# A change to a kernel

A Trainium2 kernel in raw Bass. Each change is traced through the code before it is run; then its result is given, and at the end why.

## The inputs

From the reference program:

~~~python
D_MODEL = 2048
BATCH = 1
SEQ = 256
DEPTH = 1
D_MIX = D_MODEL
D_LRU = D_MIX // 2
D_RWKV = D_MIX - D_LRU
LRU_HEADS = 8
LRU_HEAD_DIM = D_LRU // LRU_HEADS
CONV_WIDTH = 4
LRU_C = 8.0
RWKV_HEAD_DIM = 64
RWKV_HEADS = D_RWKV // RWKV_HEAD_DIM
DECAY_LORA = 64
AAA_LORA = 64
GATE_LORA = 160
RWKV_COLS = 3 * D_RWKV + DECAY_LORA + AAA_LORA + GATE_LORA
IN_COLS = 2 * D_LRU + RWKV_COLS
PEER_HEADS = 8
PEER_NKEYS = 128
PEER_EXPERTS = PEER_NKEYS * PEER_NKEYS
PEER_DQ = 256
PEER_DHALF = PEER_DQ // 2
PEER_TOPK = 16
PEER_BLOCK = 128
NORM_EPS = 1e-6
GN_EPS = 64e-5
kernel_name = "hybrid_rglru_rwkv7_peer"
~~~

The reference program's inputs, by name, type and shape:

~~~text
x: float32 [1, 256, 2048]
norm1_g: float32 [1, 2048]
w_in: float32 [1, 2048, 5408]
conv_w: float32 [1, 4, 1024]
conv_b: float32 [1, 1024]
lru_wa: float32 [1, 8, 128, 128]
lru_ba: float32 [1, 1024]
lru_wi: float32 [1, 8, 128, 128]
lru_bi: float32 [1, 1024]
lru_lambda: float32 [1, 1024]
rwkv_mu: float32 [1, 3360]
rwkv_w0: float32 [1, 1024]
rwkv_w2: float32 [1, 64, 1024]
rwkv_a0: float32 [1, 1024]
rwkv_a2: float32 [1, 64, 1024]
rwkv_g2: float32 [1, 160, 1024]
rwkv_k_k: float32 [1, 1024]
rwkv_k_a: float32 [1, 1024]
rwkv_r_k: float32 [1, 16, 64]
rwkv_lnx_w: float32 [1, 1024]
rwkv_lnx_b: float32 [1, 1024]
w_out: float32 [1, 2048, 2048]
norm2_g: float32 [1, 2048]
peer_wq: float32 [1, 2048, 2048]
peer_keys: float32 [1, 8, 2, 128, 128]
peer_u: float32 [1, 16384, 2048]
peer_v: float32 [1, 16384, 2048]
normf_g: float32 [2048]
~~~

## The kernel

This version passes the check below. Parts that the changes do not touch are left out, as marked.

~~~python
from contextlib import ExitStack
import numpy as np
import concourse.bass as bass
from concourse import mybir
F32 = mybir.dt.float32
F32R = mybir.dt.float32r
U32 = mybir.dt.uint32
BF16 = mybir.dt.bfloat16
ALU = mybir.AluOpType
ACT = mybir.ActivationFunctionType
AX_X = mybir.AxisListType.X
P = 128
SEQ = 256
NT2 = SEQ // P
D = 2048
KC = D // P
PIECE = 1024
# ... lines 18 to 22 left out
NKEY = 128
HEADS = 8
TOPK = 16
NR = 5
# ... lines 27 to 30 left out
COLS = {}
# ... lines 32 to 50 left out
N_U = NKEY
N_V = NKEY
N_QUAD = NKEY // 4
T_OUT = N_IN
T_Q = T_OUT + N_OUT
T_U = T_Q + N_Q
T_V = T_U + N_U
N_MASK = 10
TOPK_TILE = 96
ROOM = [{0, 1, 2, 3, 4, 6, 7, 8, 9}] * 3 + [{2, 3, 4, 6, 7, 8, 9}]
# ... lines 61 to 69 stand in the diff
BC_TOK = 8
# ... lines 71 to 77 stand in the diff
SHIFTED = [t for t, (kind, _) in enumerate(ORDER) if kind in ("lora", "r", "k", "v")]
MU = {t: {"r": 0, "k": CT, "v": 2 * CT, "lora": 3 * CT}[ORDER[t][0]] + ORDER[t][1] for t in SHIFTED}
MARKS = [range(9, 18), range(18, 27), range(27, 36), range(36, N_IN)]
RWKV_JOBS = ["zw", "za", "gate", "ss", "kb", "bsum", "vt", "bt", "kt",
             "m1_0", "m1_1", "m3_0", "m3_1", "m2_0", "m2_1"]
for _lv in range(1, 6):
    RWKV_JOBS += [f"y{_lv}_0", f"y{_lv}_1"]
    for _half in range(2):
        RWKV_JOBS += [f"{_kind}{_lv}_{_half}" for _kind in (("t", "tt") if _lv < 5 else ("tt",))]
# ... lines 87 to 124 left out
    for (name, i), (bank, _) in PLAN.items():
# ... lines 126 to 130 left out
def hybrid_layer_kernel(nc, a, out):
    ctx = ExitStack()
    with ctx:
        sems = {}
        def sem(name):
            if name not in sems:
                sems[name] = ctx.enter_context(nc.semaphore(name))
            return sems[name]
        base = [16512]
        def at(name, shape, dt, offset):
            return nc.alloc_sbuf_tensor_at(name, shape, dt, offset=offset)
# ... lines 142 to 146 left out
        raw_at = base[0]
# ... lines 148 to 164 left out
        ARENA = (base[0] + 31) // 32 * 32
        ARENA_F = 32768
        end = ARENA + 4 * ARENA_F
        identb = at("identb", [P, P], BF16, end)
        assert end + 256 <= nc.sbuf_usable_end, (end, nc.sbuf_usable_end)
        def ar(name, first, shape, dt=F32):
            assert first + int(np.prod(shape[1:])) * (2 if dt == BF16 else 4) // 4 <= ARENA_F, name
            return at(name, shape, dt, ARENA + 4 * first)
# ... lines 173 to 236 left out
        x2 = ar("x2", 0, [P, NT2, D])
        x2_sq = ar("x2_sq", 4096, [P, 8, 512])
        keysT = ar("keysT", 20480, [P, 2 * HEADS, NKEY])
        TK = TOPK_TILE * SEQ
# ... lines 241 to 251 left out
        sel = ar("sel", TK + 2560, [P, NT2, 3, HEADS * TOPK])
        sm = ar("sm", TK + 3328, [P, NT2, HEADS])
        sub = ar("sub", TK + 4096, [P, NT2, 2 * HEADS, P])
        oneh = ar("oneh", TK + 4096, [P, HEADS * TOPK, TOPK])
        jrow = ar("jrow", TK + 3584, [P, NT2, PICKS], BF16)
# ... lines 257 to 265 stand in the diff
        oneJT = [at(f"oneJT{i}", [P, TOK4, P], F32, raw_at + 65536 + 2048 * i) for i in range(2)]
        slots = [(2 * T_V - back) % NR for back in (5, 4)]
        first_jt = [at(f"first_jt{i}", [P, TOK4, P], F32, raw_at + 4096 * slots[1] + 2048 * i)
                    for i in range(2)]
        first_i = [at(f"first_i{i}", [P, TOK4, P], BF16, raw_at + 4096 * slots[0] + 1024 * i)
                   for i in range(N_FIRST)]
        jcast = [at(f"jcast{i}", [P, BC_TOK, P], BF16,
# ... lines 273 to 286 stand in the diff
        oneJ_dram = nc.dram_tensor("oneJ_spill", (N_TOK4, P, TOK4 * P), F32, kind="Internal").ap()
        oneI_dram = nc.dram_tensor("oneI_spill", (N_TOK4, P, TOK4 * P), BF16, kind="Internal").ap()
        def pick_bank(g):
            return ps[:, (0, 1, 5)[g % 3]]
        def gate_bank(g):
            return ps[:, 2 + g % 3]
        def one_i(g):
            return first_i[g] if g < N_FIRST else oneI[g % N_ONEI]
        def one_jt(g):
# ... lines 296 to 302 stand in the diff
        def wait_jcast(eng, g):
            c = g * TOK4 // BC_TOK
            eng.wait_ge(sem(f"jcast_in{c % N_CAST}"), 16 * (c // N_CAST + 1))
        def cast_tokens(g):
            return jcast[g * TOK4 // BC_TOK % N_CAST][:, TOK4 * g % BC_TOK:TOK4 * g % BC_TOK + TOK4]
        def sum_bank(t):
            return ps[:, 6 + t]
        full = [sem(f"bank_full{i}") for i in range(8)]
        free = [sem(f"bank_free{i}") for i in range(8)]
        raw_in = [sem(f"raw_in{i}") for i in range(NR)]
        hi_done, lo_done, mm_done = sem("hi_done"), sem("lo_done"), sem("mm_done")
        block = ctx.enter_context(nc.Block())
        def col(name, i=0, n=1):
            first = COLS[name][0] + i
# ... lines 317 to 319 left out
        rs, ssq, sd = scal[:, 0:2], scal[:, 2:4], scal[:, 4:6]
        hw0, ha0, hba, hbi, nsp = (scal[:, 6 + 8 * i:14 + 8 * i] for i in range(5))
        eps_c, gneps_c, ssq8 = scal[:, 46:47], scal[:, 47:48], scal[:, 48:56]
# ... lines 323 to 329 left out
        def wait_full(eng, name, i):
            b, n = PLAN[name, i]
            if name == "tile":
                eng.wait_ge(mm_done, 2 * i + 2)
            else:
                eng.wait_ge(full[b], FULLS[name, i])
        def wait_free(eng, name, i):
            b, n = PLAN[name, i]
            if n:
                eng.wait_ge(free[b], n)
        def wait_read(eng, name, i):
            b, n = PLAN[name, i]
            eng.wait_ge(free[b], n + 1)
        def wait_raw(eng, n, it=0, step=2 * NR):
            eng.wait_ge(raw_in[n % NR], it * (16 * step // NR) + 16 * (n // NR + 1))
        def wait_slot(eng, n, it=0, step=2 * NR):
            eng.wait_ge(mm_done, it * step + (n - NR + 1))
# ... lines 347 to 352 left out
        def _(sync):
            xv = a["x"].rearrange("o (t p) d -> p (o t) d", p=P)
            for t in range(NT2):
                for q in range(2):
                    part = slice(PIECE * q, PIECE * q + PIECE)
                    sync.dma_start(x_sb[:, t, part], xv[:, t, part]).then_inc(sem(f"x_in{t}_{q}"), 16)
# ... lines 359 to 361 left out
            def load(n, src):
                if n >= NR:
                    sync.wait_ge(mm_done, n - NR + 1)
                sync.dma_start(raw[n % NR][:, :], src).then_inc(raw_in[n % NR], 16)
# ... lines 366 to 378 left out
            def load_v(k):
                i, half = k // 2, k % 2
                cols_v = slice(PIECE * half, PIECE * half + N_V_COLS[half])
                sync.wait_ge(mm_done, 2 * T_V + max(k - 2 * V_RAWS + 1, 0))
                sync.dma_start(vraw[i % V_RAWS][:, cols_v], a["peer_v"][i, :, cols_v]).then_inc(
                    sem(f"v_in{k % (2 * V_RAWS)}"), 16)
# ... lines 385 to 391 stand in the diff
                sync.dma_start(oneI[g % N_ONEI][:, :, :].rearrange("p t i -> p (t i)"),
                               oneI_dram[g]).then_inc(sem(f"oneI_in{g % N_ONEI}"), 16)
            def load_one_j(g):
                if g >= N_ONEJ:
                    sync.wait_ge(sem("gates_made"), g - N_ONEJ + 1)
                sync.dma_start(oneJ[g % N_ONEJ][:, :, :].rearrange("p t j -> p (t j)"),
                               oneJ_dram[g]).then_inc(sem(f"oneJ_in{g % N_ONEJ}"), 16)
            for i in range(3):
                sync.wait_ge(sem(f"oneJ_out{i}"), 16 * ((N_TOK4 - i + 2) // 3))
            for i in range(2):
                sync.wait_ge(sem(f"oneI_out{i}"), 16 * (N_TOK4 // 2))
            sync.wait_ge(mm_done, 2 * T_V - 4)
# ... lines 404 to 436 stand in the diff
                pool.dma_start(masks[rows, :, :], a["consts"][rows, 3 * P:m_end].rearrange(
# ... lines 438 to 443 stand in the diff
                sem("wai_in"), 16)
            pool.dma_start(iota[:, :], a["consts"][:, P:2 * P]).then_inc(sem("iota_in"), 16)
            pool.wait_ge(sem("yR_lo"), GROUPS)
            pool.dma_start(x2[:, :, :], a["x"].rearrange("o (t p) d -> p (o t) d", p=P)).then_inc(
# ... lines 448 to 451 left out
            pool.dma_start(x2_dram, x2[:, :, :].rearrange("p t d -> p (t d)")).then_inc(
# ... lines 453 to 457 left out
            for g in range(N_TOK4):
# ... lines 459 to 462 left out
                pool.dma_start(oneI_dram[g], madeI[g % 2][:, :, :].rearrange("p t i -> p (t i)")).then_inc(
                    sem(f"oneI_out{g % 2}"), 16)
            def cast_rows(c):
                if c < N_CAST:
                    pool.wait_ge(mm_done, 2 * T_V - 4 + c // 2)
# ... lines 468 to 474 left out
            def scaled(g):
                pool.wait_ge(sem("w_done"), g // 4 + 1)
                if g >= 2:
                    pool.wait_ge(sem("gates_made"), g - 1)
                wait_one_i(pool, g)
                nc.gpsimd.tensor_tensor(
# ... lines 481 to 498 stand in the diff
            for c in range(N_CAST):
                cast_rows(c)
            for s in range(1, N_TOK4 + 7):
                if s % 2 and N_CAST <= (s + 7) // 2 < N_BC:
# ... lines 503 to 522 stand in the diff
                ins.then_inc(sem(name), 1)
                act.wait_ge(sem(name), value)
            def hi_piece(n, it=0, step=2 * NR):
                wait_raw(act, n, it, step)
                if n >= NR:
                    wait_slot(act, n, it, step)
                nc.scalar.activation(hi[n % NR][:, :], raw[n % NR][:, :], ACT.Copy).then_inc(hi_done, 1)
            def norm_root(i):
# ... lines 531 to 540 stand in the diff
                for j in range(8):
                    wait_full(act, job, j)
                    for c in range(2):
                        ins = nc.scalar.activation(hT_hi[:, 2 * j + c], bank(job, j)[
                            :, c * SEQ:(c + 1) * SEQ], ACT.Copy, scale=col(gain, 2 * j + c))
                    ins.then_inc(sem(f"{job}_hi"), 1)
            act.wait_ge(sem("consts_done"), 1)
            nc.scalar.activation(scal[:, 63:64], eps_c, ACT.Sqrt)
            for t in range(NT2):
                act.wait_ge(sem(f"x_in{t}_1"), 16)
# ... lines 551 to 559 stand in the diff
            turned_hi("x1", "g1")
            def result(t):
                kind, c = ORDER[t]
                wait_full(act, "tile", t)
                pb = bank("tile", t)[:, 0:SEQ]
                if kind == "xb":
                    if c:
                        act.wait_ge(sem("conv_done"), c)
                    nc.scalar.activation(xpad[:, 3:3 + SEQ], pb, ACT.Copy).then_inc(freed("tile", t), 1)
# ... lines 569 to 571 left out
                else:
# ... lines 573 to 575 left out
                    nc.scalar.activation(mshift[q % 2][:, 1:1 + SEQ], pb, ACT.Copy,
                                         scale=col("mu", MU[t])).then_inc(sem("mu_done"), 1)
# ... lines 578 to 582 left out
            for t in range(9):
                tile(t)
                if t == 3:
# ... lines 586 to 588 left out
                    nc.scalar.activation(lora[:, 1:3], lora[:, 1:3], ACT.Tanh, scale=0.5).then_inc(
                        sem("lora_act"), 1)
                if t == 6:
                    act.wait_ge(sem("lam_abs"), 1)
                    nc.scalar.activation(sp[1], sp[0], ACT.Exp, scale=-1.0).then_inc(sem("lam_exp"), 1)
                    act.wait_ge(sem("lam_u"), 1)
                    nc.scalar.activation(sp[3], sp[2], ACT.Ln).then_inc(sem("lam_ln"), 1)
            for g in range(GROUPS):
# ... lines 597 to 645 left out
                for c in range(4):
                    rows = slice(64 * (c % 2), 64 * (c % 2) + 64)
                    wait_full(act, f"r{c}", g)
                    nc.scalar.activation(Rm[rows, :, :].rearrange("p a b -> p (a b)"),
                                         bank(f"r{c}", g)[rows, 0:256], ACT.Copy).then_inc(
                        freed(f"r{c}", g), 1)
                    m(6 + c)
                    if c % 2:
                        act.wait_ge(sem("gvar_done"), 2 * g + c // 2 + 1)
                        nc.scalar.activation(gsd[:, c // 2], gvar[:, c // 2], ACT.Sqrt, scale=1.0 / 64,
                                             bias=gneps_c).then_inc(sem("gsd_done"), 1)
# ... lines 657 to 659 left out
                nc.scalar.activation(yR_hi[:, 2 * g:2 * g + 2, :], yT[:, :, :], ACT.Copy).then_inc(
# ... lines 661 to 667 left out
            for c in range(CT):
                wait_full(act, "lru", c)
                nc.scalar.activation(lr[:, c], bank("lru", c)[:, 0:SEQ], ACT.Tanh, scale=0.5,
                                     bias=hba[:, c:c + 1])
                nc.scalar.activation(li[:, c], bank("lru", c)[:, SEQ:2 * SEQ], ACT.Tanh, scale=0.5,
                                     bias=hbi[:, c:c + 1]).then_inc(freed("lru", c), 1)
            hi_out(4, 4)
            for c in range(CT):
                wait_read(act, "lru", c)
                ins = nc.scalar.activation(la[:, c], lr[:, c], ACT.Exp, scale=nsp[:, c:c + 1],
                                           bias=nsp[:, c:c + 1])
            ins.then_inc(sem("la_done"), 1)
            hi_out(5, 5)
            for c in range(CT):
                ins = nc.scalar.activation(lt[:, c], lr[:, c], ACT.Tanh, scale=psp[:, c:c + 1],
                                           bias=psp[:, c:c + 1])
# ... lines 684 to 686 left out
            nc.scalar.activation(lt[:, :, :], lt[:, :, :], ACT.Sqrt).then_inc(sem("om_root"), 1)
            hi_out(7, 12)
            act.wait_ge(sem("yL_f32"), 1)
# ... lines 690 to 696 stand in the diff
                wait_full(act, "sub", t)
                nc.scalar.activation(sub[:, :, t, :], bank("sub", t)[:, 0:2 * P].rearrange(
                    "p (a b) -> p a b", a=2), ACT.Copy).then_inc(freed("sub", t), 1)
            for t in range(N_Q):
# ... lines 701 to 705 left out
                nc.scalar.activation(qT[t % 2][:, :], bank("tile", T_Q + t)[:, 0:SEQ], ACT.Copy).then_inc(
# ... lines 707 to 710 left out
            def scores_in(i):
                wait_full(act, "tile", T_U + i)
                nc.scalar.activation(Zq[:, i // 4, :, i % 4], bank("tile", T_U + i)[:, 0:SEQ],
                                     ACT.Copy).then_inc(sem("z_in"), 1)
            for i in range(N_U):
# ... lines 716 to 718 left out
                if i == 4 * 30:
                    for q in range(3):
                        act.wait_ge(sem(f"oneJ_out{q}"), 16 * ((N_TOK4 - q + 2) // 3))
                    for q in range(2):
                        act.wait_ge(sem(f"oneI_out{q}"), 16 * (N_TOK4 // 2))
# ... lines 724 to 726 left out
                if i:
                    scores_in(i - 1)
# ... lines 729 to 731 left out
                        sem("best_exp"), 1)
                if i == U_FIRST:
                    for q in range(3):
# ... lines 735 to 741 stand in the diff
                act.wait_ge(sem(f"v_in{k % (2 * V_RAWS)}"), 16 * (k // (2 * V_RAWS) + 1))
                act.wait_ge(mm_done, 2 * T_V + max(k - 2 * V_HIS + 1, 0))
                nc.scalar.activation(vhi[i % V_HIS][:, cols_v], vraw[i % V_RAWS][:, cols_v],
                                     ACT.Copy).then_inc(hi_done, 1)
            def one_hot_jt(g):
                wait_jcast(act, g)
                if g < 2:
                    act.wait_ge(mm_done, 2 * T_V - 3)
                else:
                    act.wait_ge(sem("picks_out"), g - 1)
                nc.scalar.activation(one_jt(g)[:, :, :], cast_tokens(g), ACT.Abs, bias=minus_p).then_inc(
                    sem("far_made"), 1)
                act.wait_ge(sem("far_made"), g // 2 + 1)
                nc.scalar.activation(one_jt(g)[:, :, :], one_jt(g)[:, :, :], ACT.Relu, scale=-1.0,
                                     bias=one_c).then_inc(sem("oneJT_made1"), 1)
            def gates_in(g):
                act.wait_ge(sem("gates_made"), g + 1)
                nc.scalar.activation(
                    Zq[:, :, TOK4 * g:TOK4 * g + TOK4, :].rearrange(
                        "p q t k -> p q (t k)").rearrange("p q (k t) -> p q k t", k=4),
                    gate_bank(g).rearrange("p (t q k) -> p q k t", t=TOK4, k=4), ACT.Copy).then_inc(
                    sem("gates_placed"), 1)
            def weights_turned(t):
                act.wait_ge(sem("wT_out"), t + 1)
# ... lines 766 to 773 stand in the diff
                    act.wait_ge(sem("picks_summed"), 4 * b + 4)
                    nc.scalar.activation(wgt[:, 16 * b:16 * b + 16], wgt[:, 16 * b:16 * b + 16],
# ... lines 776 to 785 stand in the diff
                nc.scalar.activation(
                    a_hi[q % 2][:, part, :].rearrange("p k (g t) -> p k g t", t=TOK4),
                    Zq[:, q].rearrange("p t k -> p (t k)").rearrange(
                        "p (g k t) -> p k g t", k=4, t=TOK4)[:, part], ACT.Copy).then_inc(
                    sem("ahi_done"), 1)
            act.wait_ge(sem("gates_made"), N_TOK4)
            act.wait_ge(sem("gates_placed"), N_TOK4)
            for k in range(4):
                act_hi(0, slice(k, k + 1))
# ... lines 795 to 797 left out
            for k in range(2 * V_HIS, 2 * N_V):
                v_hi(k)
                done = k - 2 * V_HIS
# ... lines 801 to 808 stand in the diff
            V = nc.vector
            def link(ins):
                chain[0] += 1
                ins.then_inc(sem("dve_chain"), 1)
                dve.wait_ge(sem("dve_chain"), chain[0])
            def mark(ins, name, value):
                ins.then_inc(sem(name), 1)
                dve.wait_ge(sem(name), value)
# ... lines 817 to 819 left out
            def lo_piece(n, it=0, step=2 * NR):
                dve.wait_ge(hi_done, it * step + (n + 1))
                V.tensor_tensor(lo[n % NR][:, :], raw[n % NR][:, :], hi[n % NR][:, :].bitcast(F32),
                                ALU.subtract).then_inc(lo_done, 1)
            def ts(o, i, s1, s2, op0, op1=None):
                return V.tensor_scalar(o, i, s1, s2, op0, op1) if op1 is not None else \
                    V.tensor_scalar(o, i, s1, None, op0)
            def stt(o, i0, s, i1, op0, op1):
                return V.scalar_tensor_tensor(out=o, in0=i0, scalar=s, in1=i1, op0=op0, op1=op1)
            def diagonals(i):
                dve.wait_ge(sem("sd_done"), i)
                link(V.reciprocal(rs, sd))
                for t in range(NT2):
                    ts(diag[t][:, :], ident[:, :], rs[:, t:t + 1], None, ALU.mult).then_inc(
                        sem("diag_done"), 1)
            def sum_squares(i):
                dve.wait_ge(sem("squares_done"), 8 * i)
                V.tensor_reduce(ssq, ssq8.rearrange("p (t j) -> p t j", t=NT2), AX_X,
                                ALU.add).then_inc(sem("ssq_done"), 1)
# ... lines 839 to 850 left out
            mark(V.memset(eps_c, EPS), "consts_done", 1)
            for t in range(NT2):
                dve.wait_ge(sem(f"x_in{t}_0"), 16)
                link(V.tensor_tensor_reduce(
                    out=x_sq[:, t, 0:PIECE], in0=x_sb[:, t, 0:PIECE], in1=x_sb[:, t, 0:PIECE], scale=1.0,
# ... lines 856 to 863 stand in the diff
                ts(diag[t][:, :], ident[:, :], rs[:, t:t + 1], None, ALU.mult).then_inc(
                    sem("diag_done"), 1)
            dve.wait_ge(sem("cols_in"), 16)
# ... lines 867 to 869 left out
            for dst, name in ((hw0, "w0"), (ha0, "a0"), (hba, "ba"), (hbi, "bi")):
                ts(dst, colr(name), 0.5, None, ALU.mult)
# ... lines 872 to 1084 left out
            for q, (t, j) in enumerate(SUM_ORDER):
                dve.wait_ge(mm_done, 2 * T_Q - 1 + q // 4)
                xs = x2[:, t, j * 512:(j + 1) * 512]
# ... lines 1088 to 1092 left out
            def z_add(i):
                dve.wait_ge(sem("z_in"), i + 1)
                V.tensor_tensor(Zq[:, i // 4, :, i % 4], bank("tile", T_U + i)[:, SEQ:2 * SEQ],
                                Zq[:, i // 4, :, i % 4], ALU.add).then_inc(freed("tile", T_U + i), 1)
# ... lines 1097 to 1109 left out
            def head_steps(h, t):
# ... lines 1111 to 1113 left out
                def sums():
# ... lines 1115 to 1143 left out
            steps.append(lambda: dve.sem_inc(sem("best_sub"), 1))
            for t in range(NT2):
                for p in range(2):
# ... lines 1147 to 1157 left out
                            ALU.mult))
                    def total(t=t, p=p):
                        link(V.tensor_reduce(sel[:, t, p], oneh[:, :, :], AX_X, ALU.add))
# ... lines 1161 to 1169 stand in the diff
            def softmax():
                dve.wait_ge(sem("best_exp"), 1)
                for t in range(NT2):
                    link(V.tensor_reduce(sm[:, t], best[:, t], AX_X, ALU.add))
                    link(V.reciprocal(sm[:, t], sm[:, t]))
                    link(V.tensor_tensor(
                        sel[:, t, 2].rearrange("p (h k) -> p h k", h=HEADS), best[:, t],
                        sm[:, t].unsqueeze(2).broadcast_to([P, HEADS, TOPK]), ALU.mult))
                dve.sem_inc(sem("sel_done"), 1)
# ... lines 1179 to 1204 left out
            for n in range(last, 2 * T_V):
# ... lines 1206 to 1208 left out
                    for i in range(3):
                        wait_read(dve, "idx", i)
                if n > last + 1 and made < N_TOK4 and (n % 2 or tile_n % 3 == 0):
# ... lines 1212 to 1218 stand in the diff
                cols_v = slice(PIECE * half, PIECE * half + N_V_COLS[half])
                dve.wait_ge(hi_done, 2 * T_V + k + 1)
                V.tensor_tensor(vlo[i % V_RAWS][:, cols_v], vraw[i % V_RAWS][:, cols_v],
                                vhi[i % V_HIS][:, cols_v].bitcast(F32), ALU.subtract).then_inc(lo_done, 1)
            def one_hot_jt(g):
                wait_jcast(dve, g)
                if g < 2:
                    dve.wait_ge(mm_done, 2 * T_V - 3)
                else:
                    dve.wait_ge(sem("picks_out"), g - 1)
                ts(one_jt(g)[:, :, :], cast_tokens(g), p_number, None, ALU.is_equal).then_inc(
                    sem("oneJT_made0"), 1)
# ... lines 1231 to 1236 left out
            def summed(g):
                dve.wait_ge(sem("picks_chosen"), g + 1)
                V.tensor_reduce(wgt[:, TOK4 * g:TOK4 * g + TOK4],
# ... lines 1240 to 1245 stand in the diff
                if s % 2 and s + 1 < N_TOK4:
                    one_hot_jt(s + 1)
                if s % 4 == 2 and 6 <= s <= N_TOK4 + 2:
                    b = (s - 6) // 4
                    dve.wait_ge(sem("gelu_done"), b + 1)
                    part = slice(16 * b, 16 * b + 16)
                    V.tensor_tensor(wgt[:, part], wgt[:, part], idxT[:, 2, part], ALU.mult).then_inc(
# ... lines 1253 to 1257 left out
            def act_lo(q, part=slice(0, 4), step=0):
                dve.wait_ge(sem("ahi_done"), step + 1 if q == 0 else 4 + q)
                V.tensor_tensor(
                    a_lo[q % 2][:, part, :].rearrange("p k (g t) -> p k g t", t=TOK4),
                    Zq[:, q].rearrange("p t k -> p (t k)").rearrange(
                        "p (g k t) -> p k g t", k=4, t=TOK4)[:, part],
                    a_hi[q % 2][:, part, :].bitcast(F32).rearrange("p k (g t) -> p k g t", t=TOK4),
                    ALU.subtract).then_inc(sem("alo_done"), 1)
# ... lines 1266 to 1302 stand in the diff
                return nc.tensor.matmul(o, lhsT, rhs, start=start, stop=stop, skip_group_check=True)
            def project(n, o, turning=None):
                half = n % 2
# ... lines 1306 to 1313 left out
                ins.then_inc(mm_done, 1)
            def tile_part(t, half, first, last):
# ... lines 1316 to 1318 left out
                if first == 0:
                    pe.wait_ge(lo_done, n + 1)
# ... lines 1321 to 1327 left out
                if last == 8:
                    ins.then_inc(mm_done, 1)
            def tile(t, turning=None, pieces=(0, 1)):
                if 0 in pieces:
                    wait_free(pe, "tile", t)
                for n in (2 * t + q for q in pieces):
                    pe.wait_ge(lo_done, n + 1)
                    project(n, bank("tile", t)[:, 0:SEQ], turning)
            def wide_tile(t):
                wait_free(pe, "tile", t)
                for half in range(2):
                    n = 2 * t + half
                    pe.wait_ge(lo_done, n + 1)
# ... lines 1341 to 1347 left out
            def rows_out(n, act_hi, act_lo, banks, start, stop):
                for t in range(NT2):
                    ah, al = (x[:, t * P:(t + 1) * P] for x in (act_hi, act_lo))
# ... lines 1351 to 1384 left out
            for g in range(GROUPS):
# ... lines 1386 to 1394 left out
                def done(ins, name):
# ... lines 1396 to 1449 left out
                def scores(kind, width, lhs, rhs):
                    outs = [job(f"{kind}_{par}") for par in range(2)]
                    for c in range(2):
                        for t in range(NT2):
                            for q in range(2):
                                tok = slice(t * P + CHUNK * q, t * P + CHUNK * q + CHUNK)
                                at_n = width * CHUNK * (2 * c + t)
                                first, last = c == 0 and t == 0, c == 1 and t == 1
# ... lines 1458 to 1613 left out
                tile(T_Q + t, turning=None if t else "x2")
# ... lines 1615 to 1644 left out
            def weights_out(t):
                pe.wait_ge(sem("w_done"), 8 * t + 8)
                nc.tensor.transpose(sum_bank(t)[:, 0:P], wgt[:, t * P:(t + 1) * P],
                                    ident[:, :]).then_inc(sem("wT_out"), 1)
            for i in range(N_U - NR, N_U):
                wait_read(pe, "tile", T_U + i)
            for s in range(N_TOK4 + S_LAG):
                if s < N_TOK4:
                    picks(s)
                if s >= S_LAG:
# ... lines 1655 to 1677 stand in the diff
    same = (t // CHUNK) == (s // CHUNK)
    def pairs(lv):
        return ((t >> (lv + 1)) == (s >> (lv + 1))) & ((t >> lv) % 2 == 1) & ((s >> lv) % 2 == 0)
# ... lines 1681 to 1683 left out
    assert len(masks) == N_MASK
# ... lines 1685 to 1697 left out
def kernel(**inputs):
# ... lines 1699 to 1705 left out
    for t, (kind, c) in enumerate(ORDER):
        first = starts[kind] + c * P
        part = w_in[:, first:first + P]
# ... lines 1709 to 1735 left out
~~~

## The check

Each version is built for the chip and then run in the instruction-level simulator with its race detector on. The run must end, and the outputs must be finite and agree with the reference within bounds. A version can fail by a data race, a semaphore race, a deadlock, NaN or inf, wrong values, a read of memory that it has not written, or a refusal by the build. The simulator fills memory that was never written with NaN and refuses most reads of bytes that still belong to an earlier tile.

## Change 1, to the kernel above

~~~diff
--- before.py
+++ after.py
@@ -61,9 +61,10 @@
 SUM_ORDER = [(t, 2 * half + j) for half in range(2) for t in range(NT2) for j in range(2)]
 U_EXP = 50
 U_FIRST = 65
-DD = 1536
+DD = 1472
 DS = D - DD
 N_V_COLS = (PIECE, DD - PIECE)
+V_CUTS = (0, 512, 1024, DD, D)
 TOK4 = 4
 N_TOK4 = SEQ // TOK4
 S_LAG = 8
@@ -71,7 +72,7 @@
 N_BC = SEQ // BC_TOK
 N_GATHER = 6
 V_RAWS, V_HIS = 4, 3
-V_FIRST = 44
+V_FIRST, V_EVERY = 10, 6
 N_ONEJ, N_ONEI = 4, 10
 N_FIRST, N_CAST = 4, 4
 PICKS = HEADS * TOPK
@@ -257,9 +258,10 @@
         rowf = ar("rowf", TK + 3712, [P, NT2, PICKS])
         row_ids = at("row_ids", [P, NT2, PICKS], U32, mshift_at)
         wgt = at("wgt", [P, SEQ], F32, mshift_at + 1024)
-        vraw = [at(f"vraw{i}", [P, DD], F32, raw_at + 6144 * i) for i in range(V_RAWS)]
-        vlo = [at(f"vlo{i}", [P, DD], F32R, raw_at + 6144 * i) for i in range(V_RAWS)]
-        vhi = [at(f"vhi{i}", [P, DD], F32R, raw_at + 24576 + 6144 * i) for i in range(V_HIS)]
+        vraw = [at(f"vraw{i}", [P, DD], F32, raw_at + 4 * DD * i) for i in range(V_RAWS)]
+        vlo = [at(f"vlo{i}", [P, DD], F32R, raw_at + 4 * DD * i) for i in range(V_RAWS)]
+        vhi = [at(f"vhi{i}", [P, DD], F32R, raw_at + 24576 + 4 * DD * ((i + 2) % V_HIS))
+               for i in range(V_HIS)]
         oneJ = [at(f"oneJ{i}", [P, TOK4, P], F32, raw_at + 43008 + 2048 * i) for i in range(N_ONEJ)]
         oneG = [at(f"oneG{i}", [P, TOK4, P], F32, raw_at + 51200 + 2048 * i) for i in range(2)]
         oneI = [at(f"oneI{i}", [P, TOK4, P], BF16, raw_at + 55296 + 1024 * i) for i in range(N_ONEI)]
@@ -273,14 +275,18 @@
                     raw_at + 4096 * (NR + slots[i // 2]) + 2048 * (i % 2)) for i in range(N_CAST)]
         a_hi = [at(f"a_hi{i}", [P, 4, SEQ], F32R, raw_at + 43008 + 4096 * i) for i in range(2)]
         a_lo = [at(f"a_lo{i}", [P, 4, SEQ], F32R, raw_at + 51200 + 4096 * i) for i in range(2)]
-        got = [at(f"got{i}", [P, DS], F32, raw_at + o)
-               for i, o in enumerate((65536, 67584, 69632, 71680, 59392, 61440))]
-        wT = at("wT", [P, NT2, PICKS], F32, raw_at + 63488)
+        got = [at(f"got{i}", [P, DS], F32, raw_at + 59392 + 4 * DS * ((i + 3) % N_GATHER))
+               for i in range(N_GATHER)]
+        wT = at("wT", [P, NT2, PICKS], F32, raw_at + 4 * DD * V_RAWS)
+        assert 4 * DD * V_RAWS + 1024 <= 24576 and 24576 + 4 * DD * V_HIS <= 43008
+        assert 59392 + 4 * DS * 3 >= 65536 + 768 and 59392 + 4 * DS * N_GATHER <= 73728
         madeJ = [ar(f"madeJ{i}", 30720 + 512 * i, [P, TOK4, P]) for i in range(3)]
         madeI = [ar(f"madeI{i}", 32256 + 256 * i, [P, TOK4, P], BF16) for i in range(2)]
-        xr = ar("xr", 0, [P, NT2, D])
-        gf = ar("gf", 4096, [P, D])
-        xr_sq = ar("xr_sq", 6144, [P, 8, 512])
+        sums = ar("sums", 0, [P, NT2, DS])
+        xr = ar("xr", 2048, [P, NT2, DD])
+        gf = ar("gf", 6144, [P, D])
+        xr_sq = ar("xr_sq", 8192, [P, 8, DS])
+        xg = ar("xg", 13312, [P, PIECE])
         ps = ctx.enter_context(nc.psum_tensor("ps", [P, 8, 512], F32))
         jrow_dram = nc.dram_tensor("jrow_spill", (SEQ, PICKS), BF16, kind="Internal").ap()
         x2_dram = nc.dram_tensor("x2_spill", (P, NT2 * D), F32, kind="Internal").ap()
@@ -296,7 +302,7 @@
             return first_jt[g] if g < 2 else oneJT[g % 2]
         def wait_one_i(eng, g):
             if g < N_FIRST:
-                eng.wait_ge(sem(f"firstI_in{g}"), 16)
+                eng.wait_ge(sem("firstI_in"), 16 * N_FIRST)
             else:
                 k = g % N_ONEI
                 eng.wait_ge(sem(f"oneI_in{k}"), 16 * (g // N_ONEI + (1 if k >= N_FIRST else 0)))
@@ -385,7 +391,7 @@
             def load_one_i(g):
                 if g < N_FIRST:
                     sync.dma_start(first_i[g][:, :, :].rearrange("p t i -> p (t i)"),
-                                   oneI_dram[g]).then_inc(sem(f"firstI_in{g}"), 16)
+                                   oneI_dram[g]).then_inc(sem("firstI_in"), 16)
                     return
                 if g >= N_FIRST + N_ONEI:
                     sync.wait_ge(sem("oneG_made"), g - N_ONEI + 1)
@@ -404,33 +410,38 @@
             for g in range(N_FIRST):
                 load_one_i(g)
             sync.wait_ge(mm_done, 2 * T_V)
-            for s in range(N_TOK4 + S_LAG - 2):
+            for s in range(N_TOK4 + S_LAG - 3):
                 if s == 0:
                     load_one_i(N_FIRST)
                     load_one_i(N_FIRST + 1)
+                if S_LAG - 3 <= s < N_TOK4 + S_LAG - 3:
+                    load_one_j(s - S_LAG + 3)
                 if N_FIRST + 2 <= s + 2 < N_TOK4:
                     load_one_i(s + 2)
-                if s >= S_LAG - 2:
-                    load_one_j(s - S_LAG + 2)
-                if s >= V_FIRST and s < V_FIRST + 2 * V_RAWS:
-                    load_v(s - V_FIRST)
+                if s >= V_FIRST and (s - V_FIRST) % V_EVERY == 0 and s < V_FIRST + 2 * V_RAWS * V_EVERY:
+                    load_v((s - V_FIRST) // V_EVERY)
+            x2_rows = x2_dram.rearrange("p (t d) -> p t d", t=NT2)
+            sync.wait_ge(sem("alo_done"), 5)
+            sync.dma_start(sums[:, :, :], x2_rows[:, :, DD:D]).then_inc(sem("sums_in"), 16)
             for k in range(2 * V_RAWS, 2 * N_V):
                 load_v(k)
             outv = out.rearrange("o (t p) d -> p (o t) d", p=P)
-            for q in range(4):
-                part = slice((q % 2) * PIECE, (q % 2 + 1) * PIECE)
-                sync.wait_ge(sem("y_done"), q + 1)
-                sync.dma_start(outv[:, q // 2, part], xr[:, q // 2, part]).then_inc(sem("out_sent"), 16)
-            sync.wait_ge(sem("out_sent"), 64)
+            for q in range(6):
+                t, j = q // 3, (3, 0, 2)[q % 3]
+                sync.wait_ge(sem(f"y_done{t}"), q % 3 + 1)
+                first, end = V_CUTS[j], D if j == 3 else V_CUTS[j + 1] + (512 if j == 0 else 0)
+                src = sums[:, t] if j == 3 else xg[:, :] if t and j == 0 else xr[:, t, first:end]
+                sync.dma_start(outv[:, t, first:end], src).then_inc(sem("out_sent"), 16)
+            sync.wait_ge(sem("out_sent"), 96)
         @block.gpsimd
         def _(pool):
-            pool.wait_ge(sem("x_in1_1"), 16)
-            pool.wait_ge(raw_in[1], 16)
+            pool.wait_ge(mm_done, 2)
             pool.dma_start(wa2[0:64, :], a["w2"]).then_inc(sem("lora_w_in"), 16)
             pool.dma_start(wa2[64:128, :], a["a2"]).then_inc(sem("lora_w_in"), 16)
             pool.dma_start(g2[:, :, :], a["g2"].rearrange("(k p) c -> p k c", p=P)).then_inc(
                 sem("lora_w_in"), 16)
             m_end = (2 + N_MASK) * P
+            pool.wait_ge(mm_done, 6)
             pool.dma_start(blk, a["consts"][:, 2 * P:3 * P]).then_inc(sem("blk_in"), 16)
             for q in range(2):
                 rows = slice(CHUNK * q, CHUNK * q + CHUNK)
@@ -438,6 +449,7 @@
                     "p (m q) -> p m q", q=P)[:, :, rows]).then_inc(sem(f"masks_in{q}"), 16)
             pool.dma_start(d0scan[:, :], a["consts"][:, m_end:m_end + 520]).then_inc(
                 sem("scan_in"), 16)
+            pool.wait_ge(mm_done, 12)
             pool.dma_start(wai[:, 0], a["lru_wa"].rearrange("h i j -> i h j")).then_inc(
                 sem("wai_in"), 16)
             pool.dma_start(wai[:, 1], a["lru_wi"].rearrange("h i j -> i h j")).then_inc(
@@ -481,18 +493,19 @@
                     oneG[g % 2][:, :, :], one_i(g)[:, :, :],
                     wgt[:, TOK4 * g:TOK4 * g + TOK4].unsqueeze(2).broadcast_to([P, TOK4, P]),
                     ALU.mult).then_inc(sem("oneG_made"), 1)
-            v_rows = a["peer_v"].rearrange("i j (q d) -> (i j q) d", d=DS)
+            v_rows = a["peer_v"].rearrange("i j d -> (i j) d")
             def gather(k):
                 t, e = k // PICKS, k % PICKS
                 if k >= N_GATHER:
                     pool.wait_ge(sem("picks_used"), k - N_GATHER + 1)
-                elif k < 4:
+                elif k < 3:
                     pool.wait_ge(sem("picks_out"), N_TOK4)
                 else:
                     pool.wait_ge(sem("gates_made"), N_TOK4)
                 pool.indirect_dma_start(
                     out=got[k % N_GATHER][:, :], out_offset=None, in_=v_rows,
-                    in_offset=bass.IndirectOffsetOnAxis(ap=row_ids[:, t, e:e + 1], axis=0)).then_inc(
+                    in_offset=bass.IndirectOffsetOnAxis(ap=row_ids[:, t, e:e + 1], axis=0),
+                    element_offset=DD).then_inc(
                     sem(f"got_in{k % N_GATHER}"), 16)
             pool.wait_ge(sem("jrow_out"), 32)
             pool.wait_ge(sem("rows_made"), 1)
@@ -503,20 +516,20 @@
                     cast_rows((s + 7) // 2)
                 if s >= 7:
                     scaled(s - 7)
-            xr_flat = xr[:, :, :].rearrange("p t d -> p (t d)")
             for k in range(NT2 * PICKS):
                 gather(k)
                 if k >= 128 and k % 8 == 0 and k < 192:
                     q = (k - 128) // 8
-                    pool.wait_ge(sem("alo_done"), 4 + q // 2)
-                    pool.dma_start(xr_flat[:, q * 512:(q + 1) * 512],
-                                   x2_dram[:, q * 512:(q + 1) * 512]).then_inc(sem("xr_in"), 16)
+                    pool.wait_ge(sem("alo_done"), 6 + q // 2)
+                    t, part = q // 4, slice(q % 4 * (DD // 4), (q % 4 + 1) * (DD // 4))
+                    pool.dma_start(xr[:, t, part], x2_dram[:, t * D:(t + 1) * D][:, part]).then_inc(
+                        sem("rows_in"), 16)
                 if k >= 192 and k % 8 == 0 and k < 224:
                     q = (k - 192) // 8
-                    pool.wait_ge(sem("alo_done"), 9)
+                    pool.wait_ge(sem("alo_done"), 11)
                     pool.dma_start(gf[:, q * 512:(q + 1) * 512],
                                    a["normf_g"][q * 512:(q + 1) * 512].partition_broadcast(P)).then_inc(
-                        sem("gf_in"), 16)
+                        sem("rows_in"), 16)
         @block.scalar
         def _(act):
             def mark(ins, name, value):
@@ -531,10 +544,11 @@
                 act.wait_ge(sem("ssq_done"), i)
                 nc.scalar.activation(sd, ssq, ACT.Sqrt, scale=1.0 / D, bias=eps_c).then_inc(
                     sem("sd_done"), 1)
-            def squares(x, sq_out, wait_sum):
+            def squares(x, sq_out, cuts, wait_sum):
                 for q, (t, j) in enumerate(SUM_ORDER):
                     wait_sum(q, t, j)
-                    nc.scalar.activation(sq_out[:, q], x[:, t, j * 512:(j + 1) * 512], ACT.Square,
+                    first, end = cuts[j], cuts[j + 1]
+                    nc.scalar.activation(sq_out[:, q, 0:end - first], x[:, t, first:end], ACT.Square,
                                          accum_out=ssq8[:, 4 * t + j:4 * t + j + 1]).then_inc(
                         sem("squares_done"), 1)
             def turned_hi(job, gain):
@@ -551,9 +565,9 @@
                 nc.scalar.activation(x_sq[:, t, PIECE:D], x_sb[:, t, PIECE:D], ACT.Square,
                                      accum_out=ssq8[:, 2 * t + 1:2 * t + 2]).then_inc(
                     sem("x_squared"), 1)
-                act.wait_ge(sem("x_summed"), t + 1)
+                act.wait_ge(sem("row_sum"), t + 1)
                 nc.scalar.activation(sd[:, t:t + 1], ssq[:, t:t + 1], ACT.Sqrt, scale=1.0 / D,
-                                     bias=eps_c).then_inc(sem("x_root"), 1)
+                                     bias=eps_c).then_inc(sem("row_root"), 1)
             hi_piece(0)
             hi_piece(1)
             act.wait_ge(sem("cols_in"), 16)
@@ -690,7 +704,7 @@
             nc.scalar.activation(yL_hi[:, :, :], lt[:, :, :], ACT.Copy).then_inc(sem("yL_hi"), 1)
             hi_out(13, 2 * N_OUT + 1)
             nc.scalar.activation(scal[:, 63:64], eps_c, ACT.Sqrt)
-            squares(x2, x2_sq, lambda q, t, j: wait_read(act, "out", 4 * t + j))
+            squares(x2, x2_sq, (0, 512, 1024, 1536, 2048), lambda q, t, j: wait_read(act, "out", 4 * t + j))
             norm_root(1)
             turned_hi("x2", "g2")
             def scores_out(t):
@@ -735,7 +749,6 @@
                         wait_full(act, "idx", q)
                         nc.scalar.activation(idxT[:, q], bank("idx", q)[:, 0:SEQ], ACT.Copy).then_inc(
                             freed("idx", q), 1)
-            scores_in(N_U - 1)
             def v_hi(k):
                 i, half = k // 2, k % 2
                 cols_v = slice(PIECE * half, PIECE * half + N_V_COLS[half])
@@ -766,8 +779,10 @@
                 nc.scalar.activation(wT[:, t], sum_bank(t)[:, 0:P], ACT.Copy).then_inc(
                     sem("wT_in"), 1)
             act.wait_ge(sem("p_made"), 1)
+            one_hot_jt(1)
+            scores_in(N_U - 1)
             for s in range(N_TOK4 + S_LAG + 1):
-                if s % 2 == 0 and s + 1 < N_TOK4:
+                if s and s % 2 == 0 and s + 1 < N_TOK4:
                     one_hot_jt(s + 1)
                 if s % 4 == 1 and 5 <= s <= N_TOK4 + 1:
                     b = (s - 5) // 4
@@ -776,10 +791,12 @@
                                          ACT.Gelu_apprx_tanh).then_inc(sem("gelu_done"), 1)
                 if s > S_LAG:
                     gates_in(s - S_LAG - 1)
-                if s == 65:
+                if s in (54, 58):
+                    v_hi((s - 54) // 4)
+                if s == 64:
                     act.wait_ge(sem("oneJT_made0"), N_TOK4 // 2)
-                if 65 <= s < 65 + 2 * V_HIS:
-                    v_hi(s - 65)
+                if 64 <= s < 68:
+                    v_hi(s - 62)
             def act_hi(q, part=slice(0, 4)):
                 if q >= 2:
                     act.wait_ge(mm_done, 2 * T_V + 8 * (q - 1))
@@ -801,8 +818,27 @@
                 if done % 8 == 7 and done // 8 + 2 < N_QUAD:
                     act_hi(done // 8 + 2)
             nc.scalar.activation(scal[:, 63:64], eps_c, ACT.Sqrt)
-            squares(xr, xr_sq, lambda q, t, j: act.wait_ge(sem("xr_done"), q + 1))
-            norm_root(2)
+            def last_square(t, j):
+                src = sums[:, t] if j == 3 else xr[:, t, V_CUTS[j]:V_CUTS[j + 1]]
+                nc.scalar.activation(xr_sq[:, 4 * t + j, 0:V_CUTS[j + 1] - V_CUTS[j]], src, ACT.Square,
+                                     accum_out=ssq8[:, 4 * t + j:4 * t + j + 1]).then_inc(
+                    sem("squares_done"), 1)
+            act.wait_ge(sem("picks_used"), NT2 * PICKS)
+            for t in range(NT2):
+                last_square(t, 3)
+            for t in range(NT2):
+                for j in range(3):
+                    act.wait_ge(sem("xr_done"), 3 * t + j + 1)
+                    last_square(t, j)
+                act.wait_ge(sem("row_sum"), NT2 + t + 1)
+                nc.scalar.activation(sd[:, t:t + 1], ssq[:, t:t + 1], ACT.Sqrt, scale=1.0 / D,
+                                     bias=eps_c).then_inc(sem("row_root"), 1)
+            act.wait_ge(sem("row_scale"), 1)
+            act.wait_ge(sem("scaled_early"), 2)
+            for j in range(2):
+                part = slice(512 * j, 512 * j + 512)
+                ins = nc.scalar.activation(xg[:, part], xg[:, part], ACT.Copy, scale=rs[:, 1:2])
+            ins.then_inc(sem("xg_done"), 1)
         @block.vector
         def _(dve):
             chain = [0]
@@ -856,8 +892,8 @@
                     scalar=0.0, op0=ALU.mult, op1=ALU.add, accum_out=ssq8[:, 2 * t:2 * t + 1]))
                 dve.wait_ge(sem("x_squared"), t + 1)
                 V.tensor_tensor(ssq[:, t:t + 1], ssq8[:, 2 * t:2 * t + 1], ssq8[:, 2 * t + 1:2 * t + 2],
-                                ALU.add).then_inc(sem("x_summed"), 1)
-                dve.wait_ge(sem("x_root"), t + 1)
+                                ALU.add).then_inc(sem("row_sum"), 1)
+                dve.wait_ge(sem("row_root"), t + 1)
                 link(V.reciprocal(rs[:, t:t + 1], sd[:, t:t + 1]))
                 if t == 0:
                     dve.wait_ge(sem("ident_in"), 16)
@@ -1161,9 +1197,7 @@
                     steps += [one_hot, keys, total]
                 def row_numbers(t=t):
                     V.tensor_copy(jrow[:, t], sel[:, t, 1]).then_inc(sem("jrow_made"), 1)
-                    link(ts(rowf[:, t], sel[:, t, 0], float(NKEY * (D // DS)), float(D // DS - 1),
-                            ALU.mult, ALU.add))
-                    link(stt(rowf[:, t], sel[:, t, 1], float(D // DS), rowf[:, t], ALU.mult, ALU.add))
+                    link(stt(rowf[:, t], sel[:, t, 0], float(NKEY), sel[:, t, 1], ALU.mult, ALU.add))
                     if t:
                         V.tensor_copy(row_ids[:, :, :], rowf[:, :, :]).then_inc(sem("rows_made"), 1)
                 steps.append(row_numbers)
@@ -1212,7 +1246,7 @@
                     one_hots(made)
                     made += 1
             assert made == N_TOK4
-            for i in range(N_U - 3, N_U):
+            for i in range(N_U - 3, N_U - 1):
                 z_add(i)
             def v_lo(k):
                 i, half = k // 2, k % 2
@@ -1240,6 +1274,7 @@
                                 pick_bank(g).rearrange("p (t i) -> p t i", t=TOK4), AX_X,
                                 ALU.add).then_inc(sem("picks_summed"), 1)
             one_hot_jt(0)
+            z_add(N_U - 1)
             for s in range(N_TOK4 + S_LAG):
                 if 1 <= s <= N_TOK4:
                     chosen(s - 1)
@@ -1266,37 +1301,59 @@
             def picked(k):
                 t, e = k // PICKS, k % PICKS
                 dve.wait_ge(sem(f"got_in{k % N_GATHER}"), 16 * (k // N_GATHER + 1))
-                mark(stt(sum_bank(t), got[k % N_GATHER][:, :], wT[:, t, e:e + 1], sum_bank(t), ALU.mult,
+                mark(stt(sums[:, t], got[k % N_GATHER][:, :], wT[:, t, e:e + 1], sums[:, t], ALU.mult,
                          ALU.add), "picks_used", k + 1)
             for k in range(4):
                 act_lo(0, slice(k, k + 1), k)
             act_lo(1)
             dve.wait_ge(sem("wT_in"), 2)
-            for t in range(NT2):
-                V.memset(sum_bank(t), 0.0).then_inc(sem("sums_zero"), 1)
-            dve.wait_ge(sem("sums_zero"), 2)
+            dve.wait_ge(sem("sums_in"), 16)
+            picks_done = 0
             for k in range(2 * V_HIS, 2 * N_V):
                 v_lo(k)
                 done = k - 2 * V_HIS
                 if done % 8 == 7 and done // 8 + 2 < N_QUAD:
                     act_lo(done // 8 + 2)
-                picked(done)
-            for k in range(2 * N_V - 2 * V_HIS, NT2 * PICKS):
-                picked(k)
-            dve.wait_ge(sem("xr_in"), 16 * 8)
-            dve.wait_ge(sem("gf_in"), 16 * 4)
-            for q, (t, j) in enumerate(SUM_ORDER):
-                dve.wait_ge(mm_done, 2 * (T_V + N_V) - 1 + q // 4)
-                xs = xr[:, t, j * 512:(j + 1) * 512]
-                V.tensor_tensor(xs, xs, sum_bank(t) if j == 3 else ps[:, 3 * t + j], ALU.add).then_inc(
+                for _ in range(2 if done % 40 == 39 else 1):
+                    picked(picks_done)
+                    picks_done += 1
+            assert picks_done == NT2 * PICKS, picks_done
+            dve.wait_ge(sem("rows_in"), 16 * 12)
+            def add_dense(t, j):
+                dve.wait_ge(mm_done, 2 * (T_V + N_V) - 1 + t)
+                xs = xr[:, t, V_CUTS[j]:V_CUTS[j + 1]]
+                V.tensor_tensor(xs, xs, ps[:, 3 * t + j, 0:V_CUTS[j + 1] - V_CUTS[j]], ALU.add).then_inc(
                     sem("xr_done"), 1)
-            sum_squares(2)
-            dve.wait_ge(sem("sd_done"), 2)
-            link(V.reciprocal(rs, sd))
-            for q in range(4):
-                part = slice((q % 2) * PIECE, (q % 2 + 1) * PIECE)
-                stt(xr[:, q // 2, part], xr[:, q // 2, part], rs[:, q // 2:q // 2 + 1], gf[:, part],
-                    ALU.mult, ALU.mult).then_inc(sem("y_done"), 1)
+            def row_sum(t):
+                dve.wait_ge(sem("squares_done"), 8 + (5 if t == 0 else 8))
+                V.tensor_reduce(ssq[:, t:t + 1], ssq8[:, 4 * t:4 * t + 4], AX_X, ALU.add).then_inc(
+                    sem("row_sum"), 1)
+            def row_scale(t):
+                dve.wait_ge(sem("row_root"), NT2 + t + 1)
+                link(V.reciprocal(rs[:, t:t + 1], sd[:, t:t + 1]))
+            def scaled_out(t, xs, part):
+                stt(xs, xs, rs[:, t:t + 1], gf[:, part], ALU.mult, ALU.mult).then_inc(
+                    sem(f"y_done{t}"), 1)
+            for t in range(NT2):
+                for j in range(3):
+                    add_dense(t, j)
+            row_sum(0)
+            row_scale(0)
+            scaled_out(0, sums[:, 0], slice(DD, D))
+            scaled_out(0, xr[:, 0, 0:PIECE], slice(0, PIECE))
+            scaled_out(0, xr[:, 0, PIECE:DD], slice(PIECE, DD))
+            dve.wait_ge(sem("xr_done"), 6)
+            for j in range(2):
+                part = slice(512 * j, 512 * j + 512)
+                V.tensor_tensor(xg[:, part], xr[:, 1, part], gf[:, part], ALU.mult).then_inc(
+                    sem("scaled_early"), 1)
+            row_sum(1)
+            row_scale(1)
+            dve.sem_inc(sem("row_scale"), 1)
+            scaled_out(1, sums[:, 1], slice(DD, D))
+            dve.wait_ge(sem("xg_done"), 1)
+            dve.sem_inc(sem("y_done1"), 1)
+            scaled_out(1, xr[:, 1, PIECE:DD], slice(PIECE, DD))
         @block.tensor
         def _(pe):
             def mm(o, lhsT, rhs, start, stop):
@@ -1655,23 +1712,27 @@
                     gates(s - S_LAG)
             weights_out(0)
             weights_out(1)
-            pe.wait_ge(sem("wT_in"), 2)
             pe.wait_ge(sem("gates_placed"), N_TOK4)
             pe.wait_ge(sem("picks_summed"), N_TOK4)
-            for i in range(N_V):
+            def dense(i, t, chunks):
+                ah, al = (x[(i // 4) % 2][:, i % 4, t * P:(t + 1) * P] for x in (a_hi, a_lo))
+                for w, lhsT, s, e in ((vhi[i % V_HIS], ah, i == 0, False),
+                                      (vlo[i % V_RAWS], ah, False, False),
+                                      (vhi[i % V_HIS], al, False, i == N_V - 1)):
+                    for j in chunks:
+                        first, end = V_CUTS[j], V_CUTS[j + 1]
+                        ins = mm(ps[:, 3 * t + j, 0:end - first], lhsT, w[:, first:end], s, e)
+                return ins
+            for i in range(N_V - 1):
                 pe.wait_ge(sem("alo_done"), i + 1 if i < 4 else 4 + i // 4)
                 for half in range(2):
                     pe.wait_ge(lo_done, 2 * (T_V + i) + half + 1)
                     for t in range(NT2):
-                        ah, al = (x[(i // 4) % 2][:, i % 4, t * P:(t + 1) * P] for x in (a_hi, a_lo))
-                        for w, lhsT, s, e in ((vhi[i % V_HIS], ah, i == 0, False),
-                                              (vlo[i % V_RAWS], ah, False, False),
-                                              (vhi[i % V_HIS], al, False, i == N_V - 1)):
-                            for j in range(N_V_COLS[half] // 512):
-                                first = PIECE * half + 512 * j
-                                ins = mm(ps[:, 3 * t + 2 * half + j], lhsT, w[:, first:first + 512],
-                                         s, e)
+                        ins = dense(i, t, range(2 * half, 2 + half))
                     ins.then_inc(mm_done, 1)
+            pe.wait_ge(lo_done, 2 * (T_V + N_V))
+            for t in range(NT2):
+                dense(N_V - 1, t, range(3)).then_inc(mm_done, 1)
 def _consts():
     t, s = np.arange(P)[:, None], np.arange(P)[None, :]
     eye = np.eye(P)
~~~

### Trace

1. Hunks in order.
 - DD 1472, DS 576, V_CUTS (0,512,1024,1472,2048). V loads at sync steps 10,16,..
 - vraw, vlo, vhi, got and wT move. New sums, xg; xr, gf, xr_sq move in the arena.
 - firstI_in becomes one semaphore.
 - The sync loop is one step shorter and load_one_j moves ahead. sums load added, six output DMAs on y_done0/1.
 - Pool: waits on mm_done 2/6/12, full-row gather with element_offset, rows_in.
 - ACT: squares takes cuts, row_sum/row_root, moved scores_in(127) and one_hot_jt(1), v_hi at 54, 58, 64..67, new tail with xg.
 - DVE: row numbers, z_add(127) moved, picks into SBUF sums, new tail.
 - PE: wT_in wait removed, dense(); the last row is split by t.

2. Raw space. A DD row is 5888 bytes. vraw covers 0..23552 and wT 23552..24576. vhi0 is 36352..42240, vhi1 24576..30464, vhi2 30464..36352. T_V is inferred as 43+16+16+128 = 203, so slots are (1,2): first_i 4096..8192, first_jt 8192..12288, jcast 24576..32768. Does an early V load hit first_i? load_v(0) at s=10 fills bytes 0..4096 only. load_v(1) at s=16 fills 4096..5888, and the preceding load_one_j(11) waits `gates_made` 8, so the first four groups are finished. load_v(2) comes at s=22. All clear.

3. v_hi(0), v_hi(1) at s=54, 58 write 36352..42240, outside jcast and below oneJ at 43008. v_hi(2) at s=64 enters jcast: ACT's last odd one-hot is g=63 at s=62 and waited for its own Abs, while DVE's half is covered by `act.wait_ge(sem("oneJT_made0"), N_TOK4 // 2)`. Ordered.

4. got slots of 2304 bytes: got0..2 at 66304, 68608, 70912..73216; got3..5 at 59392..66304. The first three wait `picks_out` 64, after which oneJT (65536..69632) is dead. The others wait `gates_made` 64, when oneI is dead too. Top 73216 is under 73728.

5. Arena, with Zq[:, q] at 1024q words (base left out, inferred). sums 0..1152 needs q 0 and 1: `alo_done` 5 comes from four act_lo(0) pieces plus act_lo(1). xr chunks of 368 words: chunks 0,1 end at 2784 (q=2, wait 6); 2,3 at 3520 (q=3, wait 7); 4,5 at 4256 (q=4, wait 8); 6,7 at 4992 (wait 9). gf 6144..8192 needs q 6,7, and waits 11. xr_sq ends at 12800, xg is 13312..14336; both are written after all act_lo. Each wait matches.

6. Sync order: can load_one_j first block a needed load_one_i? At step s it waits gates_made s-8. chosen(s+2) needs one_i(s+2), and PE before picks(s+2) has issued gates through s-7, which is s-6 of them. No cycle. j covers s=5..68, giving 0..63; i reaches 63 at s=61. firstI_in is awaited only at its full 64, so no partial mix can satisfy it.

7. scores_in(127) follows one_hot_jt(1), while z_add(127) follows one_hot_jt(0). The one-hots need jcast and mm_done 403, neither of which needs that last score to be added; PE's projection of it is already queued before its wait_read. The loop guard `if s and` avoids a second one_hot_jt(1). No deadlock shows.

8. Picks: k runs 6..255, done 0..249, with doubles at 39,79,..,239, six of them: 256 picks. Pool at k=128 waits alo_done 6, produced at done=7, so it does not wait on the blocked gathers. Each pick is closed by `mark`. The gather row is i*128+j under 16384, exact in fp32; last element 1472+576 = 2048, the row end. Whether the builder takes `element_offset` this way is not printed.

9. PE: non-final rows issue chunks 0,1 then 2; the last row issues 0..2 for t=0 (banks 0..2), then t=1 (banks 3..5), each with one mm_done. add_dense(t) waits 2*(T_V+N_V)-1+t, so DVE reads t=0's banks while PE writes others. Earlier waits end at 2*T_V+250, before the change of meaning. Width 448 fits a bank. Removing wT_in is harmless: PE no longer writes banks 6,7 afterwards.

10. Norm tail. squares_done starts at 8; five more are sums t0, sums t1 and three of t=0, so 13; then 16. row_sum and row_root start from 2, and targets 3, 4 fit. rows_in is awaited at all 12. out_sent is six times 16 = 96. xg: `scaled_early` 2 and `row_scale` 1 precede ACT. `dve.sem_inc(sem("row_scale"), 1)` follows a `link`, so the reciprocal has landed.

11. y_done0 gets three increments, all attached to stt instructions. y_done1 differs: `scaled_out(1, sums[:, 1], slice(DD, D))` attaches one increment, then come `dve.wait_ge(sem("xg_done"), 1)` and `dve.sem_inc(sem("y_done1"), 1)`. Is the stt complete before that sem_inc? xg_done comes from ACT, gated on row_scale and scaled_early, both signalled before the stt was issued. No link or mark follows the stt. The Trainium skill's PSUM page says a sequencer-only instruction waits only for prior instructions to be dispatched, and a trailing increment is no completion signal. So the free-standing increment may bring y_done1 to 1 while the stt still writes sums[:, 1].

12. Consumer: at q=3 sync waits `y_done1` >= 1 and sends sums[:, 1] to DRAM. Either increment can satisfy that wait. Likewise at q=4, xg needs value 2, which requires both, so that one is sound. Typical timing (576 elements on DVE against two 512-wide ACT copies) lets the stt finish first, but nothing enforces it. Other printed sem_inc calls come after linked instructions (row_scale) or where the preceding softmax work is linked (sel_done); this one is not.

13. Weighing: space, counts, PSUM banks and loop orders close. The open place is y_done1, with an attached and a detached increment unordered and a wait for 1 that either meets. A race detector should name the semaphore; the sums data would be the consequence. If it treats sem_inc as ordered behind the stt, the version passes. The forecast is a semaphore race.

Verdict before the run: it fails with a semaphore race (chance of passing: 38 in 100).

### Result

The version failed with a semaphore race.

~~~text
SemaphoreRace: DVE (I-11672) increments semaphore 164:y_done1 from 1 to 2 and is not ordered after SP (I-1798)'s wait for it >= 1, which can be met by DVE (I-11670) (incremented it to 1) and also by this update: on hardware the wait may pass after either.
~~~

## Trying a fix

Steps 11 and 12 found this. DVE I-11670 is likely the `sums[:, 1]` update, I-11672 the free-standing `sem_inc`, and SP I-1798 the wait at q=3. The `sem_inc` must follow the update's completion; the other printed `sem_inc` calls in the change already do.

~~~diff
--- before.py
+++ after.py
@@ -1352,4 +1352,5 @@
             dve.sem_inc(sem("row_scale"), 1)
             scaled_out(1, sums[:, 1], slice(DD, D))
+            dve.wait_ge(sem("y_done1"), 1)
             dve.wait_ge(sem("xg_done"), 1)
             dve.sem_inc(sem("y_done1"), 1)
~~~

DVE now waits until `y_done1` is 1, which only the first attached increment can bring about, so the `sem_inc` to 2 and the last update to 3 both come after it. The sync counts 1, 2, 3 stay the same and no cycle arises, since that update waits on nothing later. The remaining risk is a second fault in the new tail that this message hid; the failure lies near the program's end, which makes that less likely. Chance of passing: 85 in 100.

The patched version passed the check.

The pass confirms that ordering the `sem_inc` behind the stt on `sums[:, 1]` removes the race, and the check found no second fault behind it; the patched version was not run on a chip. The patch cures the fault. DVE gives up going on to its `xg_done` wait while that stt still runs. A separate semaphore for the detached increment, awaited by sync for `xg`, would be another place to mend.

## Why change 1 failed

An increment that a wait did not count is safe when it is ordered after the wait, or after the increments that the wait counted; otherwise the wait may pass on the wrong update. By the Trainium skill's PSUM page a sequencer-only instruction waits only until earlier ones are dispatched, so the bare `sem_inc` could meet the wait for 1 before the increment on the `sums[:, 1]` stt did. Before the change each `y_done` increment was attached to an stt on the in-order DVE.

A chip could be harmed: SP could send `sums[:, 1]` before the stt finishes.

The trace in hindsight. The forecast was right, and steps 11 and 12 decided it. Recounted and agreeing: byte 73216 as the end of the highest gather slot, 250 + 6 = 256 picks, `alo_done` 6 to 9 and 11, `squares_done` 13 and 16, 6 * 16 = 96. Steps 2 and 7 inferred T_V = 203, and step 5 inferred Zq's base, from left-out lines. Step 12's remark on other printed `sem_inc` calls does not cover `best_sub`, whose predecessor is left out. The pass of the patched version settles, for the simulator, the `element_offset` doubt of step 8, and bears out the space, bank and loop-order checks as a whole.

To carry over. When a change adds an increment to a semaphore, such as a free-standing `sem_inc` beside increments that engine instructions carry, check for each wait that does not count it that it is ordered after that wait or after the increments that the wait counts. Otherwise a wait for the lower value can be met by the wrong update.
